# A change to a kernel

A Trainium2 kernel in raw Bass. Each change is traced through the code before it is run; then its result is given, and at the end why.

## The inputs

From the reference program:

~~~python
D_MODEL = 1024
BATCH = 1
SEQ = 256
DEPTH = 1
DEC_BATCH = 8
DEC_SEQ = 4
PAST_LEN = 2048
PAGE_SIZE = 128
D_MIX = D_MODEL
D_RET = D_MIX // 2
D_MOBA = D_MIX - D_RET
RET_HEADS = 4
RET_DK = D_RET // RET_HEADS
RET_DV = D_RET // RET_HEADS
RET_CHUNK = 128
MOBA_HEADS = 8
MOBA_HD = D_MOBA // MOBA_HEADS
MOBA_BLOCK = 256
MOBA_TOPK = 3
MOBA_Q_BLOCK = 64
N_EXPERTS = 32
TOP_K = 4
D_FF = D_MODEL
SWIGLU_LIMIT = 7.0
SWIGLU_ALPHA = 1.702
ROPE_BASE = 10000.0
EPS = 1e-5
D_IN = 4 * D_RET + 3 * D_MOBA
SPLIT_POINTS = (D_RET, 2 * D_RET, 3 * D_RET, 4 * D_RET, 4 * D_RET + D_MOBA, 4 * D_RET + 2 * D_MOBA)
NEG = -1e30
kernel_name = 'hymba_retention_moba_moe_step'
_drawn_inputs = setup_inputs
def setup_inputs(seed: int = 0) -> dict:
    key = jax.random.key(seed)
    ks = jax.random.split(key, 18)
    f32 = jnp.float32
    n_pages = PAST_LEN // PAGE_SIZE
    n_used = DEC_BATCH * n_pages
    n_phys = n_used + n_used // 4
    def nrm(k, shape, s):
        return jax.random.normal(k, shape, f32) * s
    return {
        'x_prompt': nrm(ks[0], (BATCH, SEQ, D_MODEL), 1.0),
        'x_sample': nrm(ks[1], (DEC_BATCH, DEC_SEQ, D_MODEL), 1.0),
        'cache_k': nrm(ks[2], (DEPTH, n_phys, PAGE_SIZE, MOBA_HEADS, MOBA_HD), 1.0),
        'cache_v': nrm(ks[3], (DEPTH, n_phys, PAGE_SIZE, MOBA_HEADS, MOBA_HD), 1.0),
        'state_ret': nrm(ks[4], (DEPTH, DEC_BATCH, RET_HEADS, RET_DK, RET_DV), 0.3),
        'page_table': jax.random.permutation(ks[5], n_phys)[:n_used].reshape(DEC_BATCH, n_pages).astype(jnp.int32),
        'norm1_g': 1.0 + nrm(ks[6], (DEPTH, D_MODEL), 0.02),
        'w_in': nrm(ks[7], (DEPTH, D_MODEL, D_IN), D_MODEL ** -0.5),
        'ret_norm_g': 1.0 + nrm(ks[8], (DEPTH, D_RET), 0.02),
        'w_out': nrm(ks[9], (DEPTH, D_MIX, D_MODEL), D_MIX ** -0.5),
        'norm2_g': 1.0 + nrm(ks[10], (DEPTH, D_MODEL), 0.02),
        'router_w': nrm(ks[11], (DEPTH, D_MODEL, N_EXPERTS), D_MODEL ** -0.5),
        'router_b': nrm(ks[12], (DEPTH, N_EXPERTS), 0.01),
        'w_gate_up': nrm(ks[13], (DEPTH, N_EXPERTS, D_MODEL, 2 * D_FF), D_MODEL ** -0.5),
        'b_gate_up': nrm(ks[14], (DEPTH, N_EXPERTS, 2 * D_FF), 0.01),
        'w_down': nrm(ks[15], (DEPTH, N_EXPERTS, D_FF, D_MODEL), D_FF ** -0.5),
        'b_down': nrm(ks[16], (DEPTH, N_EXPERTS, D_MODEL), 0.01),
        'final_norm_g': 1.0 + nrm(ks[17], (D_MODEL,), 0.02),
    }
def setup_inputs(seed=0):
    import zlib
    import numpy as np
    out = dict(_drawn_inputs(seed))
    spreads = {}
    factors = {'b_gate_up': 8.0, 'b_down': 8.0, 'final_norm_g': 2.853}
    for name, (base, spread) in spreads.items():
        noise = np.random.default_rng([zlib.crc32(name.encode()), seed]).standard_normal(out[name].shape)
        drawn = base * np.exp(spread * noise) if base else spread * noise
        out[name] = __import__('jax').numpy.asarray(drawn.astype(out[name].dtype))
    for name, factor in factors.items():
        out[name] = (out[name] * factor).astype(out[name].dtype)
    return out
~~~

## The kernel

This version passes the check below. Parts that the changes do not touch are left out, as marked.

~~~python
from contextlib import ExitStack
import numpy as np
import concourse.bass as bass
from concourse import mybir
F32 = mybir.dt.float32
I32 = mybir.dt.int32
U32 = mybir.dt.uint32
ALU = mybir.AluOpType
ACT = mybir.ActivationFunctionType
AXX = mybir.AxisListType.X
P = 128
D = 1024
KC = D // P
LP = 256
NS = 32
SEQS = 8
PAGES = 16
TILES = 3
TOK = LP + NS
COLS = (P, P, NS)
E = 32
F2 = 2048
SLOTS = 64
# ... lines 24 to 33 stand in the diff
RH = 4
MH = 8
SCALE = 64 ** -0.5
# ... lines 37 to 43 left out
def shape_constants():
# ... lines 45 to 49 left out
    put("ident", np.eye(P))
    put("eps", np.full((P, 1), EPS))
    put("lane", np.stack([np.arange(P) % 32, np.arange(P) % 64], 1))
    half = 64
    inv = (np.float32(10000.0) ** (-np.arange(half, dtype=np.float32) / half)).astype(np.float32)
    pos = [np.arange(P), P + np.arange(P), PAGES * P + np.arange(NS) % 4]
    ang = [(p.astype(np.float32)[:, None] * inv[None]).astype(np.float32) for p in pos]
    for name, f in (("cos", np.cos), ("sin", np.sin)):
        t = np.zeros((P, TILES * half), np.float32)
        for n, a in enumerate(ang):
            t[: len(a), n * half:(n + 1) * half] = f(a.astype(np.float64))
# ... lines 61 to 67 left out
    same = seq[:, None] == seq[None, :]
# ... lines 69 to 96 left out
    table, at = {"late": (first_late, 0)}, 0
# ... lines 98 to 104 left out
    def bank(self):
        return self.banks[self.n % 2]
# ... lines 107 to 124 left out
def build_kernel(nc, t, table, outs):
    with ExitStack() as ctx:
# ... lines 127 to 132 left out
        psum = ctx.enter_context(nc.psum_tensor("psum", [P, 8, 512], F32))
        def at(start, *dims):
            flat = arena[:, start:start + int(np.prod(dims))]
            if len(dims) == 1:
                return flat
# ... lines 138 to 145 stand in the diff
        kt_sb = at(DN, 2, 4 * 512)
        x_sb = at(DN + 4096, TILES, D)
# ... lines 148 to 161 left out
        ident = const("ident")
        cur = C0 + ncols
        gain = at(cur, 28); cur += 28
# ... lines 165 to 174 left out
        HT = cur; cur += 2304
        h_t = at(HT, KC, TOK)
        Z = cur; cur += 4608
# ... lines 178 to 183 left out
        SR = cur; cur += 4096
        s_raw = at(SR, 2, PAGES * P)
        Q = cur; cur += 3328
        mq_t = at(Q, 4, TOK)
        mk_t = at(Q + 1152, 4, TOK)
# ... lines 189 to 195 stand in the diff
        turn_1 = at(MX, TILES, RH, 64)
        q_t32 = at(SR, P)
        o_sb = (at(SR + 1024, 512), mv_s)
# ... lines 199 to 211 left out
        v_blk = at(SR, SEQS, P)
        y = at(SR, TILES, D)
        f_gain = at(SR + 3072, D)
        h2_t = at(HT, KC, TOK)
        hn = at(Z, TILES, D)
        out2 = at(Z + 3072, D)
        y_quarters = at(Z + 4096, 256)
        xt = at(HT, KC, P)
# ... lines 220 to 224 left out
        sel = at(MX, TILES, 2, SLOTS)
# ... lines 226 to 230 left out
        squares = at(HT, D)
        y_out = hn
# ... lines 233 to 244 left out
        before = at(Q + 1114, 2, 64)
# ... lines 246 to 256 left out
        iota, earlier, ones = late_const("iota"), late_const("earlier"), late_const("ones")
# ... lines 258 to 271 left out
        BLOCKS = [4, 5, 6, 0, 1, 2, 3]
        SLOT = [0, 1, 2, 0, 1, 2, 0]
        late_in, st2_stored = sem("late_in"), sem("st2_stored")
        consts_in, tables_in, gains_in, pages_in, router_in = map(sem, (
            "consts_in", "tables_in", "gains_in", "pages_in", "router_in"))
# ... lines 277 to 306 left out
        wt_in = [sem(f"wt_in{i}") for i in range(RING)]
        w_used, u_read, esel_ready, hn_copied, quarters_ready = map(sem, (
            "w_used", "u_read", "esel_ready", "hn_copied", "quarters_ready"))
# ... lines 310 to 318 left out
        mark = {}
        block = ctx.enter_context(nc.Block())
        def wait_all(engine, marks):
            for semaphore, value in marks:
                engine.wait_ge(semaphore, value)
# ... lines 324 to 328 left out
        UNITS_IN = (3, 3, 3, 3, 3, 4, 3, 3, 4, 3, 0, 0, 0, 0)
        assert sum(UNITS_IN) == K_UNITS
        @block.tensor
        def _(pe):
            A = Ring((0, 1), a_full, a_empty)
            V = Ring((2, 3), d_full, d_empty)
            mm, tr = nc.tensor.matmul, nc.tensor.transpose
            def transposes(ring, blocks, rows=P):
# ... lines 337 to 339 left out
                for src in blocks:
                    m = src.shape[1]
                    last = tr(psum[0:m, b, col:col + rows], src, ident[0:rows, 0:rows])
                    col += rows
# ... lines 344 to 347 left out
            pe.sem_inc(u_read, 1)
            pe.wait_ge(consts_in, 16)
# ... lines 350 to 357 stand in the diff
                for ring, k0 in ((A, 0), (V, 4)):
                    n = transposes(ring, [x_sb[:, tile, k * P:(k + 1) * P] for k in range(k0, k0 + 4)])
# ... lines 360 to 363 left out
            def sample_part(b):
# ... lines 365 to 367 left out
                for k in range(KC):
                    for j in range(4):
                        last = mm(psum[NS * j:NS * (j + 1), A.bank(), 0:P],
# ... lines 371 to 373 left out
            def k_unit(u):
# ... lines 375 to 382 left out
                for x in range(4):
                    for c in range(4):
                        last = mm(psum[NS * c:NS * (c + 1), bank, P * (n % 4):P * (n % 4 + 1)],
# ... lines 386 to 388 left out
            def prompt_part(b, tile):
                units = UNITS_IN[2 * b + tile]
                first = sum(UNITS_IN[0:2 * b + tile])
# ... lines 392 to 395 left out
                for k in range(KC):
                    last = mm(psum[:, bank, :], h_t[:, k, tile * P:(tile + 1) * P],
# ... lines 398 to 400 left out
                    for u in range(first + units * k // KC, first + units * (k + 1) // KC):
                        k_unit(u)
                return n
            def slot_transposes(slot):
                return [transposes(A, [z[0:COLS[tile], slot, tile, c * P:(c + 1) * P] for c in range(4)],
# ... lines 406 to 424 left out
            for g in range(2):
                for c in range(4):
                    last = mm(psum[NS * c:NS * (c + 1), 5, NS * g:NS * (g + 1)],
# ... lines 428 to 449 left out
            def own_transposes(g):
                pe.wait_ge(own_probs, g + 1)
                V.wait_empty(pe)
                tr(psum[0:NS, V.bank(), 0:P], own_s[:, g, :], ident)
                pe.wait_ge(o_recip, g + 1)
                for s in range(4):
                    last = mm(psum[NS * s:NS * (s + 1), V.bank(), P:P + 1], ident[:, s::4], sm[:, g, 50:51],
                              start=True, stop=True)
                return V.filled(last)
            def values(v, n_pt, n_own=None):
                g, q = v // 4, v % 4
                pe.wait_ge(a_empty, n_pt)
                if q == 0:
# ... lines 463 to 465 left out
                    for s in range(4):
                        mm(psum[NS * s:NS * (s + 1), 6 + g, :], pt_own[0:NS, g, s::4],
                           mv_s[0:NS, :], start=True, stop=False, skip_group_check=True)
                for x in range(2):
                    pe.wait_ge(v_in[x], 64 * (v + 1))
                    for r in range(2):
                        for s in range(4):
                            j = 2 * x + r
                            last = mm(psum[NS * s:NS * (s + 1), 6 + g, :],
                                      pt_sb[:, v % 2, j * P + s:(j + 1) * P:4],
                                      v_raw[:, x, s, 512 * r:512 * (r + 1)], start=False,
                                      stop=q == 3 and j == 3, skip_group_check=True)
# ... lines 478 to 489 left out
            for u in range(6):
                V.wait_empty(pe)
                heads = HEADS0[4 * u:4 * u + 4] if u < 2 else HEADS1[2 * (u - 2):2 * (u - 2) + 2]
                for n, h in enumerate(heads):
                    r = 64 * (h % 2)
                    tile, w = (0, P) if u < 2 else (1, LP)
                    last = mm(psum[:, V.bank(), n * w:(n + 1) * w],
# ... lines 497 to 505 left out
            mark["block6"] = (a_full, A.n)
# ... lines 507 to 516 left out
            for half, ring in ((0, A), (1, V)):
                ring.wait_empty(pe)
                b = ring.bank()
                for c in range(2):
                    for u in range(2):
                        h = 2 * (2 * half + c) + u
# ... lines 523 to 528 left out
                        last = mm(o[:, P:LP], z[:, 2, 1, 64 * h:64 * (h + 1)],
# ... lines 530 to 535 left out
            for src, sample_ring in ((rot_q, A), (rot_k, V)):
                for tile, ring in ((0, A), (1, V), (2, sample_ring)):
                    r = COLS[tile]
                    rt.append((ring, transposes(ring, [src[0:r, tile, c, :] for c in range(4)], r)))
# ... lines 540 to 547 left out
            for tile in range(3):
# ... lines 549 to 551 left out
                for h in range(RH):
                    last = mm(psum[0:w, V.bank(), h * w:(h + 1) * w], rk_t[:, h, lo:lo + w],
# ... lines 554 to 557 left out
            for tile, ring in ((0, A), (1, V)):
                ring.wait_empty(pe)
                for h in range(RH):
                    last = mm(psum[:, ring.bank(), h * P:(h + 1) * P], k_dec[:, tile, h, :],
# ... lines 562 to 572 left out
            def output_part(tile, half, bank, chunks):
                for k in chunks:
                    last = mm(psum[:, bank, :], mix_t[:, k, tile * P:(tile + 1) * P],
                              win[:, (7 + half) % 3, k, :], start=k == 4, stop=k == 3,
                              skip_group_check=True)
                return last
            def output_sample(half):
                A.wait_empty(pe)
                for k in range(KC):
                    for j in range(4):
                        last = mm(psum[NS * j:NS * (j + 1), A.bank(), 0:P], mix_t[:, k, LP:TOK],
                                  win[:, (7 + half) % 3, k, j * P:(j + 1) * P],
                                  start=k == 0, stop=k == KC - 1)
                mark[f"w_out_s{half}"] = (a_empty, A.filled(last))
            def retention_output(tile):
                A.wait_empty(pe)
                for h in range(RH):
                    o = psum[:, A.bank(), h * P:(h + 1) * P]
                    last = mm(o, sc_p[:, tile, h, :], z_rv[:, tile, h * P:(h + 1) * P],
                              start=True, stop=tile == 0, skip_group_check=True)
                    if tile == 1:
                        last = mm(o, qd_t[:, h, :], st1[:, h, :], start=False, stop=True,
                                  skip_group_check=True)
                mark["ret_out"] = (a_empty, A.filled(last))
            def sample_retention_output():
                A.wait_empty(pe)
                o = [psum[NS * h:NS * (h + 1), A.bank(), 0:P] for h in range(RH)]
                for h in range(RH):
                    mm(o[h], sc_s[0:NS, h, :], z_rv[0:NS, 2, h * P:(h + 1) * P],
                       start=True, stop=False, skip_group_check=True)
                for s in range(SEQS):
                    for h in range(RH):
                        last = mm(o[h], qdm_flat[:, h, NS * s:NS * (s + 1)], state[:, s, h, :],
                                  start=False, stop=s == SEQS - 1, skip_group_check=True)
# ... lines 607 to 610 left out
            def sample_state(h):
                pe.wait_ge(vblk_ready, h + 1)
                for half in range(2):
                    V.wait_empty(pe)
                    last = mm(psum[:, V.bank(), :], k_dec[0:NS, 2, h, :],
                              v_blk[0:NS, 4 * half:4 * half + 4, :], start=True, stop=True)
# ... lines 617 to 646 left out
            def logits(tile):
                w = COLS[tile]
                for k in range(KC):
                    last = mm(psum[0:w, LOGITS[tile], E * tile:E * (tile + 1)], h2_t[:, k, tile * P:tile * P + w],
                              rw[:, k, :], start=k == 0, stop=k == KC - 1)
                return last
            def norm_transposes(tile):
                for ring, k0 in ((A, 0), (V, 4)):
                    transposes(ring, [hn[:, tile, k * P:(k + 1) * P] for k in range(k0, k0 + 4)])
# ... lines 656 to 667 left out
            transposes(A, [hn[0:NS, 2, k * P:(k + 1) * P] for k in range(KC)], NS)
# ... lines 669 to 681 left out
            def count(tile, lhs, src, **flags):
                return mm(psum[:, 5, E * tile:E * (tile + 1)], lhs, picked[:, src, :],
                          skip_group_check=True, **flags)
# ... lines 685 to 689 left out
            pe.wait_ge(picked_ready, 3)
            count(1, earlier, 1, start=False, stop=True)
# ... lines 692 to 710 stand in the diff
                for u in units:
                    tile, half = u // 2, u % 2
                    if u >= 2:
                        pe.wait_ge(comb_added, m * 5 + (u - 1))
                    if u < 4:
                        last = mm(psum[:, 3 + half, :], sgt[:, P * tile:P * (tile + 1)],
                                  out2[:, 512 * half:512 * (half + 1)], start=True, stop=True)
                    else:
                        for j in range(4):
                            last = mm(psum[NS * j:NS * (j + 1), 3, 0:256], sgt[:, 2 * P:2 * P + NS],
                                      out2[:, 256 * j:256 * (j + 1)], start=True, stop=True)
                    last.then_inc(comb_full, 1)
            def bias(n, e):
                pe.wait_ge(u_read, n * 2 + (e + 1))
                for b, g in ((0, 0), (1, 1), (0, 1), (1, 0)):
                    mm(psum[64 * g:64 * (g + 1), b, :], esel[E * b:E * (b + 1), e, :],
                       bgu[E * b:E * (b + 1), g, :], start=True, stop=False, skip_group_check=True)
            def turn_a(n, e):
                pe.wait_ge(a_ready, n * 2 + (e + 1))
                for m in range(4):
                    last = tr(psum[:, 5, P * m:P * (m + 1)], a_sb[:, m::4], ident)
                last.then_inc(at_full, 1)
            def combine_last(m):
# ... lines 734 to 736 left out
                for u in range(6):
                    tile, half = u // 2, u % 2
# ... lines 739 to 741 left out
                    mm(psum[0:w, 3 + half, :], sgt[:, P * tile:P * tile + w],
                       out2[:, 512 * half:512 * (half + 1)], start=True, stop=True)\
                        .then_inc(comb_full, 1)
            def pair(n, landed, ahead):
                pe.wait_ge(xt_ready, n + 1)
                pe.wait_ge(esel_ready, n + 1)
# ... lines 748 to 763 stand in the diff
                        pe.wait_ge(out_ready, n * 2 + 1)
                        combine(n, range(2))
# ... lines 766 to 769 left out
                        for tile in range(3):
                            last = tr(psum[:, 7, P * tile:P * (tile + 1)],
                                      selg[:, tile].rearrange("p a b -> p (a b)"), ident)
                        last.then_inc(sgt_full, 1)
                    else:
# ... lines 775 to 778 left out
                        if ahead:
                            gather(n + 1, 1)
# ... lines 781 to 796 stand in the diff
            for tile in range(TILES):
                last = count(3, ones, tile, start=tile == 0, stop=tile == TILES - 1)
            last.then_inc(rank_full, 1)
            pe.wait_ge(gates_ready, 1)
            for tile in range(3):
                last = tr(psum[0:E, 2, P * tile:P * (tile + 1)], gates[:, tile, 0:E], ident)
            last.then_inc(gt_full, 1)
            pe.wait_ge(bias_in, 48)
# ... lines 805 to 814 stand in the diff
            pair(PAIRS - 2, in_turn(PAIRS // 2 - 1, 0), True)
            pair(PAIRS - 1, in_turn(PAIRS // 2 - 1, 1), False)
# ... lines 817 to 828 left out
        def _(act):
# ... lines 830 to 835 left out
            def copy(out, in_, scale=1.0):
                return nc.scalar.activation(out, in_, ACT.Copy, scale=scale)
            def evacuate(out, rows=P, width=512):
                A.wait_full(act)
                A.emptied(copy(out, psum[0:rows, A.bank(), 0:width]))
# ... lines 841 to 845 left out
            def evacuate_scaled(dst, w, tile, chunks, gains):
                A.wait_full(act)
                for n, k in enumerate(chunks):
                    ins = copy(dst[:, k, tile * P:tile * P + w],
                               psum[:, A.bank(), n * w:(n + 1) * w], scale=gains[:, k:k + 1])
                A.emptied(ins)
            def evacuate_t(dst, tile):
                w = COLS[tile]
                A.wait_full(act)
                A.emptied(copy(dst[:, 0:4, tile * P:tile * P + w],
# ... lines 856 to 858 left out
            def square(tile):
                r = COLS[tile]
                act.wait_ge(x_in[tile], 16)
                link(nc.scalar.activation(at(MX, D)[0:r], x_sb[0:r, tile, :], ACT.Square,
                                          accum_out=stat[0:r, tile:tile + 1]))
            def square_root(tiles):
                nc.scalar.activation(stat[:, 3 + tiles.start:3 + tiles.stop], stat[:, tiles], ACT.Sqrt,
                                     scale=1.0 / D, bias=const("eps")).then_inc(x_rms, 1)
            square(2)
            square_root(slice(2, 3))
            act.wait_ge(x_rstd, 1)
            copy(x_sb[0:NS, 2, :], x_sb[0:NS, 2, :], scale=stat[0:NS, 8:9]).then_inc(x_scaled, 1)
            act.wait_ge(d_empty, 1)
            evacuate_scaled(h_t, P, 0, range(4), gain)
            evacuate_scaled(h_t, P, 1, range(4), gain)
            evacuate_scaled(h_t, NS, 2, range(KC), gain)
            square(0)
            square(1)
            square_root(slice(0, 2))
            act.wait_ge(x_rstd, 2)
            act.wait_ge(zeroed, 2)
            def evacuate_block(dst, tile=0):
                A.wait_full(act)
                A.emptied(copy(dst[:, tile, :], psum[:, A.bank(), :], scale=stat[:, 6 + tile:7 + tile]))
# ... lines 883 to 886 left out
            def probabilities(g):
                act.wait_ge(soft_bias, g + 1)
                for b in range(8):
                    s = s_raw[:, g, 256 * b:256 * (b + 1)]
                    ins = nc.scalar.activation(s, s, ACT.Exp, bias=sm[:, g, 24 + b:25 + b],
                                               scale=SCALE, accum_out=sm[:, g, 40 + b:41 + b])
                ins.then_inc(probs_ready, 1)
                nc.scalar.activation(own_s[:, g, :], own_s[:, g, :], ACT.Exp,
                                     bias=sm[:, g, 32:33], scale=SCALE,
# ... lines 896 to 915 left out
            for u in range(2):
                for g in range(2):
                    dst = q_own[64 * u:64 * (u + 1), g, :, 16 * u:16 * (u + 1)]
                    src = mq_t[64 * u:64 * (u + 1), :, LP + 16 * g:LP + 16 * (g + 1)]
                    ins = copy(dst.rearrange("p c (i s) -> p c s i", i=4), src.rearrange("p c (s i) -> p c s i", s=4))
# ... lines 921 to 947 left out
            for b in range(MH):
                ins = nc.scalar.activation(s_prompt[:, b, :], s_prompt[:, b, :], ACT.Exp,
                                           bias=pm[:, 16 + b:17 + b], scale=SCALE,
                                           accum_out=pm[:, 32 + b:33 + b])
            for h in range(MH):
                s = s_prompt[:, 8 + 2 * h:10 + 2 * h, :]
                ins = nc.scalar.activation(s, s, ACT.Exp, bias=pm[:, 24 + h:25 + h], scale=SCALE,
# ... lines 955 to 984 left out
            nc.scalar.activation(stat[:, 36:48], stat[:, 24:36], ACT.Sqrt, scale=1.0 / P,
                                 bias=const("eps")).then_inc(std_ready, 1)
            evacuate_pt(7)
            evacuate_scaled(mix_t, P, 0, range(4), gain[:, 16:20])
            evacuate_scaled(mix_t, NS, 2, range(4), gain[:, 16:20])
            def root(n, tile):
                act.wait_ge(y_ready, n + 1)
                link(nc.scalar.activation(hn[:, tile, :], y[:, tile, :], ACT.Square,
                                          accum_out=stat[:, 9 + tile:10 + tile]))
                nc.scalar.activation(stat[:, 12 + tile:13 + tile], stat[:, 9 + tile:10 + tile], ACT.Sqrt,
                                     scale=1.0 / D, bias=const("eps")).then_inc(y_std, 1)
            def scaled(n, tile):
                act.wait_ge(y_rstd, n + 1)
                copy(hn[:, tile, :], y[:, tile, :], scale=stat[:, 15 + tile:16 + tile])\
# ... lines 999 to 1006 left out
            evacuate_scaled(h2_t, P, 0, range(4), gain[:, 8:16])
            evacuate_scaled(h2_t, NS, 2, range(KC), gain[:, 8:16])
            root(2, 1)
            scaled(2, 1)
            evacuate_scaled(h2_t, P, 1, range(4), gain[:, 8:16])
            act.wait_ge(hn_ready, 2)
            copy(hn[NS:2 * NS, 2, :], hn[0:NS, 2, :]).then_inc(hn_copied, 1)
            act.wait_ge(d4_ready, 1)
            nc.scalar.activation(top_w, top_w, ACT.Exp).then_inc(e4_ready, 1)
            def gathered(n):
# ... lines 1017 to 1023 stand in the diff
                    act.wait_ge(glu_ready, n * 2 + (e + 1))
                    nc.scalar.activation(sg_sb, g_sb, ACT.Sigmoid, scale=ALPHA).then_inc(sigm_ready, 1)
                    act.wait_ge(at_full, n * 2 + (e + 1))
                    copy(at_sb.rearrange("p q t -> p (q t)"), psum[:, 5, :]).then_inc(at_ready, 1)
                    if e == 0:
                        act.wait_ge(sgt_full, n + 2)
# ... lines 1030 to 1036 stand in the diff
                    ins.then_inc(out_ready, 1)
            gathered(0)
            with act.Fori(0, PAIRS - 1) as n:
# ... lines 1040 to 1048 left out
            for tile in range(3):
# ... lines 1050 to 1052 left out
                nc.scalar.activation(stat[:, 53 + tile:54 + tile], stat[:, 50 + tile:51 + tile], ACT.Sqrt,
                                     scale=1.0 / D, bias=const("eps")).then_inc(sq_ready, 1)
        @block.vector
        def _(dve):
# ... lines 1057 to 1063 left out
            def evacuate(out, rows=P, width=512):
                V.wait_full(dve)
                V.emptied(v.tensor_copy(out, psum[0:rows, V.bank(), 0:width]))
# ... lines 1067 to 1071 left out
            def evacuate_scaled(dst, w, tile, chunks, gains):
                V.wait_full(dve)
                for n, k in enumerate(chunks):
                    ins = v.tensor_scalar(dst[:, k, tile * P:tile * P + w],
# ... lines 1076 to 1078 left out
            def evacuate_t(dst, tile):
                w = COLS[tile]
                V.wait_full(dve)
                V.emptied(v.tensor_copy(dst[:, 0:4, tile * P:tile * P + w],
                                        psum[:, V.bank(), 0:4 * w].rearrange("p (c w) -> p c w", c=4)))
            evacuate(gain, width=28)
            dve.wait_ge(pages_in, 16)
            for s in range(4):
                part = slice(32 * s, 32 * (s + 1))
                ins = v.tensor_scalar(k_rows[part].rearrange("p (g n) -> p g n", g=2),
                                      page_all[part].rearrange("p (g s n) -> p s g n", g=2, s=4)[:, s],
                                      32.0, const("lane")[part, 0:1], ALU.mult, ALU.add)
# ... lines 1091 to 1094 left out
            evacuate_scaled(h_t, P, 0, range(4, 8), gain)
            evacuate_scaled(h_t, P, 1, range(4, 8), gain)
# ... lines 1097 to 1100 left out
            def k_transposes(first, last):
                for u in range(first, last):
# ... lines 1103 to 1113 left out
            for j in range(2):
                part = slice(64 * j, 64 * (j + 1))
                ins = v.tensor_scalar(v_rows_new[part], page_all[part].rearrange("p (s m two) -> p s m two", s=SEQS, two=2)
                                      [:, :, :, j], 64.0, const("lane")[part, 1:2], ALU.mult, ALU.add)
            link(ins)
            v.tensor_copy(v_rows, v_rows_new).then_inc(v_rows_ready, 1)
            for s in range(4):
                for c in range(4):
                    src = q_t32[32 * c:32 * (c + 1), :].rearrange("p (u w g s i) -> p s u g w i", u=2, w=2, g=2, s=4)
                    for u in range(2):
                        dst = qk[32 * s:32 * (s + 1), :, 4 * c + 2 * u:4 * c + 2 * u + 2,
                                 16 * u + s:16 * (u + 1):4]
                        ins = v.tensor_copy(dst, src[:, s, u])
# ... lines 1127 to 1152 left out
            def heads_to_mix(g):
                V.wait_full(dve)
                ps = psum[:, V.bank(), :].rearrange("p (c s h i) -> p c s h i", c=4, s=4, h=MH)
                for c in range(4):
                    for u in range(2):
                        dst = mix_t[64 * u:64 * (u + 1), 4 + c, LP + 16 * g:LP + 16 * (g + 1)]
                        ins = v.tensor_copy(dst.rearrange("p (s i) -> p s i", s=4),
# ... lines 1160 to 1179 left out
            def rotate(w, waits):
                for semaphore, value in waits:
                    dve.wait_ge(semaphore, value)
# ... lines 1183 to 1193 left out
            for u in range(6):
# ... lines 1195 to 1199 left out
                else:
                    h = 2 * (u - 2)
                    dst = s_prompt[:, 8 + 2 * h:12 + 2 * h, :].rearrange("p (h b) t -> p h b t", h=2)
                    src = psum[:, V.bank(), :].rearrange("p (h b t) -> p h b t", h=2, b=2)
# ... lines 1204 to 1229 left out
            for semaphore, value in mark["prompt_o"]:
                dve.wait_ge(semaphore, value)
# ... lines 1232 to 1260 left out
            def new_states(h):
                for half in range(2):
                    V.wait_full(dve)
                    s = state[:, 4 * half:4 * half + 4, h, :]
# ... lines 1265 to 1293 left out
            evacuate_scaled(mix_t, P, 1, range(4), gain[:, 16:20])
            heads_to_mix(1)
            dve.wait_ge(y_in, 32)
            lo, hi = slice(0, 512), slice(512, D)
# ... lines 1298 to 1313 left out
            evacuate_scaled(h2_t, P, 0, range(4, 8), gain[:, 8:16])
# ... lines 1315 to 1317 left out
            evacuate_scaled(h2_t, P, 1, range(4, 8), gain[:, 8:16])
            def one_hot(n, slots, first, gated):
                dst = selg if gated else sel
                wide = [P, TILES, 2, SLOTS]
                r = rankm[:, :, bass.ds(first, 2)].unsqueeze(3).broadcast_to(wide)
                i = slots.unsqueeze(1).unsqueeze(1).broadcast_to(wide)
                if not gated:
                    v.tensor_tensor(dst, i, r, ALU.is_equal).then_inc(sel_ready, 1)
                    return
                v.tensor_tensor(dst, i, r, ALU.is_equal).then_inc(selg_eq, 1)
                dve.wait_ge(selg_eq, n + 1)
                w = gates[:, :, bass.ds(first, 2)].unsqueeze(3).broadcast_to(wide)
                v.tensor_tensor(dst, dst, w, ALU.mult).then_inc(selg_ready, 1)
# ... lines 1331 to 1382 left out
            def choose_bias(first):
                v.tensor_copy(esel[0:2 * E], late_const("expert")[0:2 * E, bass.ds(first, 2)].unsqueeze(2)
                              .broadcast_to([2 * E, 2, SLOTS]))\
                    .then_inc(esel_ready, 1)
# ... lines 1387 to 1393 stand in the diff
                    v.tensor_scalar(two(l_sb), u[:, :, :, 1], LIMIT, -LIMIT, ALU.min, ALU.max)\
                        .then_inc(u_read, 1)
# ... lines 1396 to 1406 left out
            def added(n):
                for i in range(5):
                    tile, half = i // 2, i % 2
                    dve.wait_ge(comb_full, n * 5 + (i + 1))
                    if i < 4:
                        dst, got = y[:, tile, 512 * half:512 * (half + 1)], psum[:, 3 + half, :]
                    else:
                        dst, got = y_quarters, psum[:, 3, 0:256]
                    v.tensor_tensor(dst, got, dst, ALU.add).then_inc(comb_added, 1)
            def added_last(n, units):
                for i in units:
                    tile, half = i // 2, i % 2
                    w = COLS[tile]
                    dve.wait_ge(comb_full, n * 5 + (i + 1))
                    dst = y[0:w, tile, 512 * half:512 * (half + 1)]
                    v.tensor_tensor(dst, psum[0:w, 3 + half, :], dst, ALU.add).then_inc(comb_added, 1)
# ... lines 1423 to 1440 left out
            with dve.If(more > 0):
# ... lines 1442 to 1464 left out
                with dve.Fori(PAIRS, more + PAIRS) as n:
                    first = dve.value_load(work_i[0:1, 0, bass.ds(n - PAIRS, 1)], min_val=0, max_val=E - 2)
# ... lines 1467 to 1470 left out
                    one_hot(n, slots, first, False)
                    dve.wait_ge(sgt_full, n + 1)
                    one_hot(n, slots, first, True)
                    choose_bias(first)
# ... lines 1475 to 1497 left out
        def _(pool):
# ... lines 1499 to 1537 left out
            pool.wait_ge(*mark["block6"])
# ... lines 1539 to 1571 left out
        def _(sp):
            head = table["lane"][0] + 2
            sp.dma_start(consts[:, 0:head], t["shape_consts"][:, 0:head]).then_inc(consts_in, 16)
            sp.dma_start(x_sb[0:NS, 2, :], x_s).then_inc(x_in[2], 16)
            sp.dma_start(x_sb[:, 0, :], x_p[:, 0, :]).then_inc(x_in[0], 16)
# ... lines 1577 to 1583 stand in the diff
                if b >= 3:
                    sp.wait_ge(*mark[f"block{b - 3}"])
                src = w_in[:, :, 512 * BLOCKS[b]:512 * (BLOCKS[b] + 1)] if b < 7 else \
                    w_out[:, :, 512 * (b - 7):512 * (b - 6)]
                sp.dma_start(win[:, b % 3], src).then_inc(win_in[b % 3], 16)
            def store(prompt, sampled, slot, done):
                sp.dma_start(prompt[0, 0].rearrange("(t p) h d -> p t (h d)", p=P),
                             z[:, slot, 0:2, :]).then_inc(done, 16)
                sp.dma_start(sampled[0].rearrange("s i h d -> (s i) (h d)"),
                             z[0:NS, slot, 2, :]).then_inc(done, 16)
# ... lines 1594 to 1605 left out
            load_block(7)
            load_block(8)
            wait_all(sp, mark["prompt_t"])
# ... lines 1609 to 1625 stand in the diff
                .then_inc(router_in, 16)
            sp.wait_ge(*mark["pt7"])
            sp.wait_ge(y_zero, 1)
            sp.dma_start(y[:, 0:2, :], x_p).then_inc(y_in, 16)
# ... lines 1630 to 1654 stand in the diff
                    sp.wait_ge(w_used, i * TURN + (u + 1))
                    load_part(i * 4 + part // PARTS, part % PARTS, part % RING)
            for part in range(RING + (E * PARTS - RING) // TURN * TURN, E * PARTS):
                sp.wait_ge(w_used, part - RING + 1)
                load_turn(part)
            more = extra_pairs(sp)
            with sp.If(more > 0):
                sp.wait_ge(work_ready, 1)
# ... lines 1663 to 1669 stand in the diff
            for tile in range(2):
                sp.wait_ge(yo_ready, tile + 1)
# ... lines 1672 to 1680 left out
_INS = ["x_prompt", "x_sample", "cache_k", "cache_v", "state_ret", "page_table", "norm1_g", "w_in",
        "ret_norm_g", "w_out", "norm2_g", "router_w", "router_b", "w_gate_up", "b_gate_up",
# ... lines 1683 to 1698 left out
~~~

## The check

Each version is built for the chip and then run in the instruction-level simulator with its race detector on. The run must end, and the outputs must be finite and agree with the reference within bounds. A version can fail by a data race, a semaphore race, a deadlock, NaN or inf, wrong values, a read of memory that it has not written, or a refusal by the build. The simulator fills memory that was never written with NaN and refuses most reads of bytes that still belong to an earlier tile. The race detector takes semaphore waits and drains, with what follows from them, as order. Queue order serves between TensorE's matmuls and transposes, except in the row-tile case below; on another engine it does not order a compute instruction's write after an earlier compute instruction's read, whatever the distance. It also counts as data races, when nothing orders them, two engines on one PSUM bank and 32-partition quadrant, reads included; two matmuls from different row tiles of one tiling mode into one bank and quadrant; and two Pool instructions in which different Q7 cores both read or both write the same 16 partitions, the cores being counted from each operand's start partition. A wait on an engine's compute instruction covers its earlier compute instructions. Most reads of SBUF or PSUM bytes last written under another tensor's name are refused, padding included.

## Change 1, to the kernel above

~~~diff
--- before.py
+++ after.py
@@ -24,10 +24,10 @@
 PAIRS = E // 2
 ROUNDS = -(-TOK // SLOTS)
 EXTRA = 18
-RING = 8
-WSLOT = 4096
-PLACE = (0, 6, 7, 4, 5, 3, 1, 2)
-PARTS = 6
+RING = 4
+WSLOT = 8192
+PLACE = (3, 2, 0, 1)
+PARTS = 3
 BIG = 1.0e4
 NEG = -1.0e30
 EPS = 1e-5
@@ -138,8 +138,8 @@
             names = "abcd"[:len(dims)]
             return flat.rearrange(f"p ({' '.join(names)}) -> p {' '.join(names)}",
                                   **dict(zip(names, dims)))
-        gate_slot = [at(WSLOT * place, 2, F2) for place in PLACE]
-        down_slot = [at(WSLOT * place, 4, D) for place in PLACE]
+        gate_slot = [at(WSLOT * place, 4, F2) for place in PLACE]
+        down_slot = [at(WSLOT * place, 2, 4, D) for place in PLACE]
         win = at(0, 3, KC, 512)
         state = at(12288, SEQS, RH, P)
         DN = 16384
@@ -189,7 +189,7 @@
         qk = at(Q + 2304, 2, 16, NS)
         MX = cur; cur += 2304
         mix_t = at(MX, KC, TOK)
-        gain2_in = at(SR + 256, 256)
+        gain2_in = at(SR + 256, 512)
         q_own = at(MX + D, 2, 4, NS)
         k_rows = at(MX + D + 256, 2 * PAGES).bitcast(U32)
         v_rows_new = at(MX + D + 288, SEQS, PAGES // 2).bitcast(U32)
@@ -350,8 +350,8 @@
             pe.wait_ge(gains_in, 64)
             V.wait_empty(pe)
             tr(psum[:, V.bank(), 0:20], gain_in[0:20, :], ident[0:20, 0:20])
-            for m in range(2):
-                last = tr(psum[:, V.bank(), 20 + 4 * m:24 + 4 * m], gain2_in[0:4, m::2], ident[0:4, 0:4])
+            for m in range(4):
+                last = tr(psum[:, V.bank(), 20 + 2 * m:22 + 2 * m], gain2_in[0:2, m::4], ident[0:2, 0:2])
             V.filled(last)
             for tile in range(2):
                 pe.wait_ge(x_in[tile], 16)
@@ -692,19 +692,19 @@
             count(2, ones, 1, start=False, stop=True).then_inc(rank_full, 1)
             def gather(n, kk):
                 pe.wait_ge(sel_ready, n + 1)
-                for m in range(2):
-                    for bank in range(2):
-                        cols = slice(512 * bank + 256 * kk + m, 512 * bank + 256 * (kk + 1), 2)
-                        o = psum[:, 6 + bank, P * (2 * kk + m):P * (2 * kk + m + 1)]
-                        for tile in range(2):
-                            mm(o, hn[:, tile, cols], sel[:, tile].rearrange("p a b -> p (a b)"),
-                               start=tile == 0, stop=False, skip_group_check=True)
-                    for bank in range(2):
-                        cols = slice(512 * bank + 256 * kk + m, 512 * bank + 256 * (kk + 1), 2)
-                        o = psum[:, 6 + bank, P * (2 * kk + m):P * (2 * kk + m + 1)]
-                        rows = slice(NS * bank, NS * (bank + 1))
-                        last = mm(o, hn[rows, 2, cols], sel[rows, 2].rearrange("p a b -> p (a b)"),
-                                  start=False, stop=True, skip_group_check=True)
+                for m in range(4):
+                    cols = slice(512 * kk + m, 512 * (kk + 1), 4)
+                    o = psum[:, 6 + kk, P * m:P * (m + 1)]
+                    for tile in range(2):
+                        mm(o, hn[:, tile, cols], sel[:, tile].rearrange("p a b -> p (a b)"),
+                           start=tile == 0, stop=False, skip_group_check=True)
+                    if m % 2:
+                        for x in range(2):
+                            cols = slice(512 * kk + m - 1 + x, 512 * (kk + 1), 4)
+                            o = psum[:, 6 + kk, P * (m - 1 + x):P * (m + x)]
+                            rows = slice(NS * x, NS * (x + 1))
+                            last = mm(o, hn[rows, 2, cols], sel[rows, 2].rearrange("p a b -> p (a b)"),
+                                      start=False, stop=True, skip_group_check=True)
                 if kk == 1:
                     last.then_inc(xt_full, 1)
             def combine(m, units):
@@ -748,16 +748,16 @@
                 bias(n, 0)
                 for e in range(2):
                     lhs = slice(SLOTS * e, SLOTS * (e + 1))
-                    for kk in range(4):
+                    for kk in range(2):
                         slot, value = landed(PARTS * e + kk)
                         pe.wait_ge(wt_in[slot], value)
-                        for m in range(2):
+                        for m in range(4):
                             for b in range(2):
                                 for g in range(2):
                                     c = 1024 * g + 512 * b
-                                    last = mm(psum[64 * g:64 * (g + 1), b, :], xt[:, 2 * kk + m, lhs],
+                                    last = mm(psum[64 * g:64 * (g + 1), b, :], xt[:, 4 * kk + m, lhs],
                                               gate_slot[slot][:, m, c:c + 512], start=False,
-                                              stop=kk == 3 and m == 1, skip_group_check=True)
+                                              stop=kk == 1 and m == 3, skip_group_check=True)
                         last.then_inc(w_used, 1)
                     if e == 0:
                         pe.wait_ge(sgt_ready, n + 1)
@@ -781,16 +781,16 @@
                         pe.wait_ge(comb_added, n * 5 + 5)
                     pe.wait_ge(at_ready, n * 2 + (e + 1))
                     pe.wait_ge(out_ready, n * 2 + (e + 1))
+                    slot, value = landed(PARTS * e + 2)
+                    pe.wait_ge(wt_in[slot], value)
                     for q in range(2):
-                        slot, value = landed(PARTS * e + 4 + q)
-                        pe.wait_ge(wt_in[slot], value)
                         for m in range(4):
                             for g in range(2):
                                 last = mm(psum[64 * g:64 * (g + 1), 2, :],
                                           at_sb[:, m, SLOTS * q:SLOTS * (q + 1)],
-                                          down_slot[slot][:, m, 512 * g:512 * (g + 1)],
+                                          down_slot[slot][:, q, m, 512 * g:512 * (g + 1)],
                                           start=q == 0 and m == 0, stop=q == 1 and m == 3)
-                        last.then_inc(w_used, 1)
+                    last.then_inc(w_used, 1)
             pe.wait_ge(hn_copied, 1)
             gather(0, 0)
             gather(0, 1)
@@ -805,10 +805,10 @@
             pe.sem_inc(out_ready, 1)
             pe.sem_inc(sgt_full, 1)
             def in_turn(i, half):
-                return lambda part: ((12 * half + part) % RING, i * 48 + 16 * ((12 * half + part) // RING + 1))
+                return lambda part: ((6 * half + part) % RING, i * 96 + 32 * ((6 * half + part) // RING + 1))
             def in_extra(n):
-                return lambda part: (part % RING, n * 32 + (16 * (part // RING) - 112)) if part % RING < 4 else \
-                    (part, n * 16 + 144)
+                return lambda part: (part % RING, n * 64 + (32 * (part // RING) - 224)) if part % RING < 2 else \
+                    (part, n * 32 + 288)
             with pe.Fori(0, PAIRS // 2 - 1) as i:
                 pair(i * 2, in_turn(i, 0), True)
                 pair(i * 2 + 1, in_turn(i, 1), True)
@@ -1017,7 +1017,7 @@
                 act.wait_ge(xt_full, n + 1)
                 for k in range(KC):
                     ins = copy(xt[:, k, :], psum[:, 6 + k // 4, P * (k % 4):P * (k % 4 + 1)],
-                               scale=gain[:, 20 + 4 * (k % 2) + k // 2:21 + 4 * (k % 2) + k // 2])
+                               scale=gain[:, 20 + 2 * (k % 4) + k // 4:21 + 2 * (k % 4) + k // 4])
                 ins.then_inc(xt_ready, 1)
             def pair(n, ahead):
                 for e in range(2):
@@ -1030,7 +1030,7 @@
                         copy(sgt, psum[:, 7, 0:TILES * P]).then_inc(sgt_ready, 1)
                     elif ahead:
                         gathered(n + 1)
-                    act.wait_ge(w_used, n * 12 + PARTS * (e + 1))
+                    act.wait_ge(w_used, n * 6 + PARTS * (e + 1))
                     for g in range(2):
                         ins = copy(out2[64 * e:64 * (e + 1), 512 * g:512 * (g + 1)],
                                    psum[64 * g:64 * (g + 1), 2, :])
@@ -1387,7 +1387,7 @@
             def pair(n, ahead):
                 for e in range(2):
                     m = n * 2 + e
-                    dve.wait_ge(w_used, n * 12 + (PARTS * e + 4))
+                    dve.wait_ge(w_used, n * 6 + (PARTS * e + 2))
                     u = psum[:, 0:2, :].rearrange("p b (f two) -> p b f two", two=2)
                     two = lambda w: w.rearrange("p (b f) -> p b f", b=2)
                     v.tensor_scalar(two(g_sb), u[:, :, :, 0], LIMIT, None, ALU.min).then_inc(glu_ready, 1)
@@ -1577,7 +1577,7 @@
             sp.dma_start(gain_in[0:8, :], t["norm1_g"][0].rearrange("(k p) -> k p", p=P)).then_inc(gains_in, 16)
             sp.dma_start(gain_in[8:16, :], t["norm2_g"][0].rearrange("(k p) -> k p", p=P)).then_inc(gains_in, 16)
             sp.dma_start(gain_in[16:20, :], t["ret_norm_g"][0].rearrange("(k p) -> k p", p=P)).then_inc(gains_in, 16)
-            sp.dma_start(gain2_in[0:4, :], t["norm2_g"][0].rearrange("(k c) -> k c", k=4)).then_inc(gains_in, 16)
+            sp.dma_start(gain2_in[0:2, :], t["norm2_g"][0].rearrange("(k c) -> k c", k=2)).then_inc(gains_in, 16)
             sp.dma_start(page_all, t["page_table"].rearrange("s n -> (s n)").partition_broadcast(P)).then_inc(pages_in, 16)
             sp.dma_start(x_sb[:, 1, :], x_p[:, 1, :]).then_inc(x_in[1], 16)
             def load_block(b):
@@ -1609,17 +1609,21 @@
             sp.dma_start(state.rearrange("p s h v -> p (s h) v"),
                          t["state_ret"][0].rearrange("s h k v -> k (s h) v")).then_inc(state_in, 16)
             def load_part(e, part, slot):
-                if part < 4:
+                if part < 2:
                     src = w_gu[e] if isinstance(e, int) else w_gu[bass.ds(e, 1)].rearrange("a d f -> (a d) f")
-                    src, dst = src[256 * part:256 * (part + 1), :], gate_slot[slot]
+                    for half in range(2):
+                        first = 512 * part + 256 * half
+                        sp.dma_start(gate_slot[slot][64 * half:64 * (half + 1)],
+                                     src[first:first + 256, :].rearrange("(p m) n -> p m n", p=64))\
+                            .then_inc(wt_in[slot], 16)
                 else:
                     src = w_dn[e] if isinstance(e, int) else w_dn[bass.ds(e, 1)].rearrange("a d f -> (a d) f")
-                    src, dst = src[512 * (part - 4):512 * (part - 3), :], down_slot[slot]
-                sp.dma_start(dst, src.rearrange("(p m) n -> p m n", p=P)).then_inc(wt_in[slot], 16)
+                    for half in range(2):
+                        sp.dma_start(down_slot[slot][:, half],
+                                     src[512 * half:512 * (half + 1), :].rearrange("(p m) n -> p m n", p=P))\
+                            .then_inc(wt_in[slot], 16)
             def load_turn(t):
                 load_part(t // PARTS, t % PARTS, t % RING)
-            sp.wait_ge(*mark["block6"])
-            load_turn(0)
             sp.wait_ge(kdec_ready, 1)
             sp.dma_start(rw, t["router_w"][0].rearrange("(k p) e -> p k e", p=P)).then_inc(router_in, 16)
             sp.dma_start(rb, t["router_b"][0:1].partition_broadcast(P).rearrange("p a e -> p (a e)"))\
@@ -1630,25 +1634,22 @@
             sp.dma_start(y[0:NS, 2, :], x_s).then_inc(y_in, 16)
             sp.dma_start(f_gain, t["final_norm_g"].partition_broadcast(P)).then_inc(fg_in, 16)
             sp.wait_ge(v_used, V_SETS)
-            load_turn(1)
-            load_turn(2)
+            load_turn(0)
             sp.wait_ge(st2_ready, 1)
             sp.dma_start(late, t["shape_consts"][:, ncols:ncols + late_cols]).then_inc(late_in, 16)
             sp.wait_ge(ret_ready, 1)
             sp.wait_ge(*mark["vblk3"])
-            load_turn(3)
-            load_turn(4)
+            load_turn(1)
             sp.wait_ge(state_stored, 16)
             for b in range(2):
                 sp.dma_start(bgu[E * b:E * (b + 1)],
                              t["b_gate_up"][0].rearrange("e (g b c) -> b e g c", g=2, b=2)[b]).then_inc(bias_in, 16)
-            load_turn(5)
             sp.wait_ge(moe_zero, 1)
             sp.dma_start(out2[0:E, :], t["b_down"][0]).then_inc(bias_in, 16)
             sp.wait_ge(*mark["w_out"])
-            load_turn(6)
-            load_turn(7)
-            TURN = 24
+            load_turn(2)
+            load_turn(3)
+            TURN = 12
             with sp.Fori(0, (E * PARTS - RING) // TURN) as i:
                 for u in range(TURN):
                     part = RING + u
@@ -1663,7 +1664,7 @@
                 with sp.Fori(PAIRS, more + PAIRS) as n:
                     e = sp.value_load(work_i[0:1, 0, bass.ds(n - PAIRS, 1)], min_val=0, max_val=E - 2)
                     for part in range(2 * PARTS):
-                        sp.wait_ge(w_used, n * 12 + max(0, part - RING + 1))
+                        sp.wait_ge(w_used, n * 6 + max(0, part - RING + 1))
                         load_part(e + part // PARTS, part % PARTS, part % RING)
             with sp.Else():
                 sp.nop()
~~~

### Trace

1. Hunks in order.
- Constants: `RING` 8→4, `WSLOT` 4096→8192, `PLACE`, `PARTS` 6→3.
- `gate_slot` and `down_slot` become 8192 words each.
- `gain2_in` grows to 512 columns.
- Gain transposes: four of 2 rows, PSUM columns 20–27.
- `gather`: one bank per `kk`, four `m` groups, sample matmuls after each odd `m`.
- `pair` on TensorE: 2 gate parts of 4 `m`; `w_used` once for the whole down part.
- `in_turn`, `in_extra`: 32 per load.
- ScalarE and VectorE: gain index and `w_used` counts.
- SP: 2-row gain load, two DMAs per part, moved `load_turn` calls, `TURN` 12, extra loop counts.

2. Arena. Slot 0 is words 24576–32767, slot 1 is 16384–24575, slot 2 is 0–8191, slot 3 is 8192–16383. Does any load land earlier than its bytes are free? Old turns 1 and 2 went to places 6 and 7 after `v_used`; new turn 0 covers those same words at the same point. Old turns 3 and 4 (places 4, 5) followed `mark["vblk3"]`; new turn 1 covers them there. Words 0–16383 held `win` (12288 words) and `state`; turns 2 and 3 now wait for `mark["w_out"]`, after `state_stored` too. All are the same or later points.

3. Removed wait: `sp.wait_ge(*mark["block6"])` goes with the early `load_turn(0)`. Its only printed dependant on SP is that load into `win[0]`, and the new load of those words follows `mark["w_out"]`. Pool keeps its own `block6` wait. Nothing is left uncovered in the printed lines.

4. Gains. `gain2_in[0:2]` row k holds norm2_g[512k:512k+512]. Transpose m puts norm2_g[512k+4p+m] at column 20+2m+k. The ScalarE read for k is column `20 + 2*(k%4) + k//4`. `xt[:, k]` partition p comes from hn column 512(k//4)+(k%4)+4p, so the match is exact. All 28 columns are written, and `gains_in` still receives four loads for 64. The enlarged `gain2_in` is words SR+256 to SR+767, below `o_sb` at SR+1024; some layout lines are left out.

5. Weight layout. Half h writes partitions 64h+p with rows 512·part+256h+4p+m, which equals 512·part+4(64h+p)+m. That agrees with `xt[:, 4 * kk + m, lhs]`. The down load puts row 512q+4p+m at `[p, q, m]`, as `at_sb[:, m, 64q:64q+64]` needs from `a_sb[:, m::4]`. Operand widths stay 512.

6. Semaphore counts. Each load gives two increments of 16 to `wt_in[slot]`. Could 32 be met by mixed loads? Reloading a slot waits for `w_used` at `part - RING + 1`, after TensorE consumed the previous load, which needed its full total. So one load per slot is in flight.
- `in_turn(0,0)`, part 0: slot 0, value 32. Part 5: slot 1, value 64. Half 1, part 5: index 11, slot 3, value 96.
- i=1 starts at 128 for slot 0, the fourth load: 12 parts per turn is 3 loads per slot.
- Last, i=7, half 1, part 5: slot 3, 672+96=768, and 96 parts / 4 = 24 loads × 32 = 768.
- Extra, n=16: slot 0 gets 1024−224=800, then 832; n=17 gets 864. Slot 2 gets 512+288=800. All follow from 768.

7. SP loop: (96−4)//12 = 7 trips cover parts 4–87, with waits i·12+u+1 = part−3. The tail covers 88–95. In extras part 4 waits 6n+1, slot 0's release. `w_used` counts 3 per expert, 6 per pair: VectorE waits 6n+3e+2 after both gate parts; ScalarE waits 6n+3(e+1) after the down part. No circular wait appears: expert 1's part 5 needs part 1's release, which comes in expert 0's gate phase.

8. `gather(0, 0)`, run once by hand, bank 6.
- m=0: tile 0 `start=True`, tile 1 added, columns 0–127.
- m=1: tile 0 `start=True`, columns 128–255, tile 1 added.
- Then x=0: `hn[0:32, 2, cols]` with `sel[0:32, 2]` into bank 6 columns 0–127; then x=1: `hn[32:64, ...]` with `sel[32:64, 2]` into bank 6 columns 128–255.

9. Question on bits: does m=0 survive? A start clears the written bits of the whole 2 KiB bank over the quadrants written, as the Trainium skill's PSUM page states. The m=1 start therefore clears the bits of columns 0–127 while that group is still open. The x=0 matmul then overwrites the prompt sum with the sample part alone. The old order finished each group with its sample matmul before the next start in that bank. Even `m` chunks of `xt` lose all prompt tokens: finite, wrong values.

10. Question on row tiles: the x=0 operands start at partition 0 with 32 rows, x=1 at partition 32 with 32 rows. These are two row tiles of the same 32-row mode. Both outputs span 128 partitions of bank `6 + kk`, all four quadrants. The Trainium skill's PSUM page says different row tiles may not access one bank at the same time and that software must order them; TensorE queue order does not do so here. Nothing lies between the two `mm` calls: no wait, no increment. Formerly `rows = slice(NS * bank, ...)` paired row tile 0 with bank 6 and row tile 1 with bank 7, so they never shared one. Disjoint columns do not help, since the conflict is per bank and quadrant.

11. Reach: `gather(0, 0)` runs unconditionally after `hn_copied`, and the pair repeats at m=1 and m=3 for every `kk`. The copied rows 32–63 of `hn` are covered by that wait.

12. Down matmuls: the single wait for `PARTS * e + 2` covers both `q` halves, since the value includes both DMAs. Bank 2 accumulates as before.

13. Ranking: the row-tile conflict of step 10 arises during the run at the first gather on every schedule. The lost sums of step 9 would show only in the outputs at the end. The forecast is a data race on PSUM bank 6, with wrong values behind it.

Verdict before the run: it fails with a data race (chance of passing: 3 in 100).

### Result

The version failed with a data race.

~~~text
PsumBankConflict: PSUM bank conflict (core 0): PE WRITE(psum) and the earlier PE WRITE(psum) both use PSUM bank 6, partitions 0-31, and nothing orders them: the earlier instruction is PE instruction #1434 and engine PE is only synchronized with PE instructions through #1429. PSUM collision: two Tensor Engine matmuls from different row tiles (stationary operands at SBUF partitions 0 and 32, tiling mode 32x128) write the same PSUM bank quadrant (partitions 0-127 and 0-127) without ordering. The PE array runs different row tiles of one tiling mode concurrently; on trn2 this is NRT error 1004 (PSUM_COLLISION) at 4 or more fp32 columns per matmul and silently wrong sums at 1-2 columns.
Prior Instruction I-1737 :  PE Matmult out=[dt.float32@psum_set+3072:[[4096, 128], [1, 128]]] in=[dt.float32@arena_set+50050:[[53176, 32], [1, 128]], dt.float32@arena_set+39298:[[53176, 32], [4, 128]]] start_tensor_calc=False stop_tensor_calc=True tile_size=(32, 128) tile_position=(0, 0) 
Current Instruction I-1738 :  PE Matmult out=[dt.float32@psum_set+3200:[[4096, 128], [1, 128]]] in=[dt.float32@arena_set+1751682:[[53176, 32], [1, 128]], dt.float32@arena_set+1740931:[[53176, 32], [4, 128]]] start_tensor_calc=False stop_tensor_calc=True tile_size=(32, 128) tile_position=(32, 0) 
~~~

## Trying a fix

Steps 9 and 10 already found this fault. I-1737 at `psum_set+3072` is x=0 from row tile (0, 0); I-1738 at 3200 is x=1 from (32, 0), both in bank 6. Each `m` must close before the next start, with one row tile per bank.

~~~diff
--- before.py
+++ after.py
@@ -699,11 +699,7 @@
                         mm(o, hn[:, tile, cols], sel[:, tile].rearrange("p a b -> p (a b)"),
                            start=tile == 0, stop=False, skip_group_check=True)
-                    if m % 2:
-                        for x in range(2):
-                            cols = slice(512 * kk + m - 1 + x, 512 * (kk + 1), 4)
-                            o = psum[:, 6 + kk, P * (m - 1 + x):P * (m + x)]
-                            rows = slice(NS * x, NS * (x + 1))
-                            last = mm(o, hn[rows, 2, cols], sel[rows, 2].rearrange("p a b -> p (a b)"),
-                                      start=False, stop=True, skip_group_check=True)
+                    rows = slice(NS * kk, NS * (kk + 1))
+                    last = mm(o, hn[rows, 2, cols], sel[rows, 2].rearrange("p a b -> p (a b)"),
+                              start=False, stop=True, skip_group_check=True)
                 if kk == 1:
                     last.then_inc(xt_full, 1)
~~~

Bank 6 now takes sample matmuls from row tile 0 only and bank 7 from row tile 32 only, as before the change. Each 128-column sum is complete before the next `start=True` clears the bank's bits, so no addend is lost. The matmul count and `xt_full` stay the same. The remaining risk is in parts the failed run never reached: the two-DMA weight counts and the regrouped down matmuls. The printed counts agree, so a pass is likely. Chance of passing: 88 in 100.

The patched version passed the check.

The patched version passed in the simulator and was not run on a chip. The patch cures both the row-tile conflict and the lost sums, and keeps the larger loads. No run tested the sums alone. It no longer issues the two row tiles back to back: the kernel before the change did so in different banks, change 1 in one bank. The message reports only the fault of step 10; step 9 describes the other one. "Each `m` must close before the next start" is too strong: with `start=True` only on the bank's first matmul, the sums would also survive. "One row tile per bank" is too strong as well: an ordering wait between the two row tiles would also remove the conflict.

## Why change 1 failed

Two rules apply, both from the Trainium skill's PSUM page; the run stopped on the first. TensorE matmuls from different row tiles of one tiling mode must not write one bank and quadrant unordered. A start inside a group that is still open in the same bank and quadrant makes that group's next matmul overwrite.

Before the change, `rows = slice(NS * bank, NS * (bank + 1))` kept each row tile to its own bank, and each `m` finished its sample matmuls before the next start.

The fault is real on a chip too: these matmuls are 128 columns wide, and the page gives error 1004 from 4 columns up.

The trace in hindsight. The forecast before the first run was right, and for the right cause. Step 10 decided it.

Step 9's second fault is a real consequence of the failing code, but that run stopped before the outputs were compared, so the fault never showed by itself. The patched version lacks it, because each `m` ends with its own sample matmul.

The pass also settles, for the simulator, the doubts of steps 3 and 4 about left-out layout and SP lines, and the load and semaphore counts of steps 5 to 7, since the patch leaves those lines alone. Nothing printed shows whether the run entered the extra loop, so the counts for n=16 and n=17 rest on the trace.

To carry over. When a change regroups small-row matmuls, list for each one its tiling mode, its row tile and its PSUM bank and quadrants: two different row tiles of one mode in one bank and quadrant, adjacent or not, need an ordering wait or an explicit drain between them, or separate banks or quadrants, and a start must not fall inside another group still open in the same bank and quadrant.
